# A change to a kernel

A Trainium2 kernel in raw Bass. Each change is traced through the code before it is run; then its result is given, and at the end why.

## The inputs

From the reference program:

~~~python
D_MODEL = 1024
BATCH = 1
SEQ = 512
DEPTH = 1
CHUNK = 64
N_PREV_CHUNKS = 8
BAND_CHUNKS = N_PREV_CHUNKS + 1
N_HEADS = 16
HEAD_DIM = 64
D_ATTN = N_HEADS * HEAD_DIM
D_CONV = D_MODEL
CONV_WIDTH = 3
MAX_REL = 256
D_FF = 4 * D_MODEL
N_BRANCHES = 2
EPS = 1e-6
NEG_INF = -1e30
DEPTH_2 = 2
F32 = jnp.float32
N_MIXERS = 4
GRID_W = 64
MEM_LEN = 256
NORM_EPS = 1e-6
ATT_HEADS = 16
ATT_KV_HEADS = 4
ATT_HEAD_DIM = D_MODEL // ATT_HEADS
ATT_Q_W = ATT_HEADS * ATT_HEAD_DIM
ATT_KV_W = ATT_KV_HEADS * ATT_HEAD_DIM
ROPE_THETA = 10000.0
WINDOW = 128
ATT_BLOCK = 128
NA_ROWS_MAX = 8
NA_COLS = 16
NA_QCOLS = 16
NA_KCOLS = NA_QCOLS + NA_COLS
X_HEADS = 4
X_HEAD_DIM = 128
X_W = X_HEADS * X_HEAD_DIM
HG_KEY_DIM = 128
HG_HEADS = D_MODEL // HG_KEY_DIM
HG_VAL_DIM = D_MODEL // HG_HEADS
HG_W = HG_HEADS * HG_KEY_DIM
HG_CHUNK = 16
SSM_INNER = 2 * D_MODEL
SSM_HEAD_DIM = 64
SSM_HEADS = SSM_INNER // SSM_HEAD_DIM
SSM_GROUPS = 8
SSM_HEADS_PER_GROUP = SSM_HEADS // SSM_GROUPS
def setup_inputs(seed=0):
    out = dict(first_inputs(seed))
    for name, value in second_inputs(seed + 1).items():
        if name != "x":
            out[name + "_2"] = value
    return out
def setup_inputs(seed=0):
    import zlib
    import numpy as np
    out = dict(_drawn_inputs(seed))
    spreads = {}
    factors = {'q_norm_g': 8.0,
     'k_norm_g': 8.0,
     'conv_b': 4.901,
     'b_gate': 8.0,
     'mem_norm_g_2': 4.602,
     'a_sink_2': 8.0,
     'b_lb_logits_2': 60.632,
     'ffn_conv_b_2': 4.283,
     'b_norm_g_2': 8.0}
    for name, (base, spread) in spreads.items():
        noise = np.random.default_rng([zlib.crc32(name.encode()), seed]).standard_normal(out[name].shape)
        drawn = base * np.exp(spread * noise) if base else spread * noise
        out[name] = jnp.asarray(drawn.astype(out[name].dtype))
    for name, factor in factors.items():
        out[name] = (out[name] * factor).astype(out[name].dtype)
    return out
~~~

## The kernel

This version passes the check below. Parts that the changes do not touch are left out, as marked.

~~~python
import itertools
from contextlib import ExitStack
import numpy as np
import concourse.bass as bass
from concourse import mybir
F32 = mybir.dt.float32
F32R = mybir.dt.float32r
ALU = mybir.AluOpType
ACT = mybir.ActivationFunctionType
P = 128
T = 512
D = 1024
DT = D // P
BLOCKS = T // P
# ... lines 15 to 17 left out
RING = 6
SLOT_TILES = 8
BANKS = 4
# ... lines 21 to 24 left out
P_BUFS = 2 * (LOOK + 1)
# ... lines 26 to 28 left out
X_HEADS = 4
FF2 = 2816 // P
HG_HEADS, HG_CHUNK = 8, 16
CHUNKS = T // HG_CHUNK
# ... lines 33 to 69 left out
        self.name, self.cbs, self.kt = name, cbs, kt
        self.first_slot, self.first_cb, self.prev = first_slot, first_cb, prev
        self.slots = cbs * kt // SLOT_TILES
        self.lead = name in LEAD
# ... lines 74 to 80 left out
def place_accumulators(stages, names):
    last, turn = {}, 0
    for name in names:
        st = stages[name]
        st.banks, st.before = [], []
# ... lines 86 to 93 left out
class Order:
    def __init__(self, eng, own):
        self.eng, self.own, self.count, self.last = eng, own, {}, None
    def wait(self):
        if self.last is not None:
            self.eng.wait_ge(*self.last)
    def __call__(self, ins, sem=None):
        sem = self.own if sem is None else sem
        ins.then_inc(sem, 1)
        self.count[sem] = self.count.get(sem, 0) + 1
        self.last = (sem, self.count[sem])
# ... lines 105 to 109 left out
        self.first, self.tiles, self.second = first, tiles, second
    def __getitem__(self, index):
        _, k, cols = index
        return self.first[:, k, cols] if k < self.tiles else self.second[:, k - self.tiles, cols]
class Unit:
    def __init__(self, q, k, width, bias, scale, sink, v, out_part, out_cols, last, dst, heads_bias=None):
        self.q, self.k, self.width, self.bias, self.scale, self.sink = q, k, width, bias, scale, sink
        self.v, self.out_part, self.out_cols, self.last, self.dst = v, out_part, out_cols, last, dst
        self.heads_bias = heads_bias
def build(nc, stream, x_in, mem_in, consts_in, rope_in, params_in, masks_in, ext_in, out):
# ... lines 120 to 122 left out
    for name, cbs, kt in STAGES:
# ... lines 124 to 129 left out
    with ExitStack() as ctx:
        def sem(name):
            return ctx.enter_context(nc.semaphore(name))
        KB = 1024
# ... lines 134 to 136 left out
        w_raw = sb("w_raw", [RING, D], 0)
        w_lo = sb("w_lo", [RING, SLOT_TILES, P], 0, F32R)
        w_hi = sb("w_hi", [RING, SLOT_TILES, P], 24 * KB, F32R)
        x_res = sb("x_res", [DT, T], 48 * KB)
        h_hi = sb("h_hi", [DT, T], 64 * KB, F32R)
        h_lo = sb("h_lo", [DT, T], 80 * KB, F32R)
# ... lines 143 to 148 left out
        small = {}
        for name, n in [("zero", 1), ("k_g8", 1), ("half_gate_b", 16), ("lower", 16), ("one_less", 16), ("less_one", 16), ("eps_d", 1), ("eps_q", 1),
# ... lines 151 to 158 left out
        rope = sb("rope", [2, T], at)
        ffn_tmp = sb("ffn_tmp", [2, T], at)
        at += 4 * KB
        rstd_in = sb("rstd_in", [T], at)
        at += 2 * KB
        arena = at
        assert base + arena + 96 * KB <= nc.sbuf_usable_end, (base + arena + 96 * KB, nc.sbuf_usable_end)
# ... lines 166 to 171 stand in the diff
        qk = ar("qk", [2 * DT, T], 0)
        v_tok1 = ar("v_tok1", [BLOCKS, D], 32)
        o_all = ar("o_all", [DT, T], 0)
        o_lo1 = ar("o_lo1", [DT, T], 0, F32R)
        o_hi1 = ar("o_hi1", [DT, T], 32, F32R)
        y_conv = ar("y_conv", [DT, T], 48)
        y_lo = ar("y_lo", [DT, T], 48, F32R)
# ... lines 179 to 189 left out
        up_hi, up_lo = Joined(x0_hi, 1, h_hi[:, 1:, :]), Joined(x0_lo, 1, h_lo[:, 1:, :])
# ... lines 191 to 194 left out
        o_lo2 = ar("o_lo2", [12, T], 0, F32R)
# ... lines 196 to 204 left out
        hid_hi = ar("hid_hi", [FF2, T], 0, F32R)
        hid_lo = ar("hid_lo", [FF2, T], 44, F32R)
# ... lines 207 to 222 left out
        def const(name, n=P):
            c = CONST_COLS[name]
            return consts[:, c:c + n]
# ... lines 226 to 228 left out
        acc = [ctx.enter_context(nc.psum_tensor(f"acc{i}", [P, T], F32)) for i in range(BANKS)]
        ps_s = [ctx.enter_context(nc.psum_tensor(f"ps_s{i}", [P, T], F32)) for i in range(2)]
        ps_t = ctx.enter_context(nc.psum_tensor("ps_t", [P, T], F32))
        ps_o = ctx.enter_context(nc.psum_tensor("ps_o", [P, T], F32))
# ... lines 233 to 238 left out
        loaded = [sem(f"loaded{i}") for i in range(RING)]
# ... lines 240 to 242 left out
        split_made = sem("split_made")
# ... lines 244 to 247 left out
        banks = [*acc, *ps_s, ps_o]
# ... lines 249 to 252 left out
        h_ready = sem("h_ready")
        x_hi_made = sem("x_hi_made")
# ... lines 255 to 261 left out
        o_ready = sem("o_ready")
        y_ready = sem("y_ready")
        m_ready = sem("m_ready")
        u_ready = sem("u_ready")
        hid_ready = sem("hid_ready")
        x_ready = sem("x_ready")
        sq_ready = sem("sq_ready")
# ... lines 269 to 274 stand in the diff
        hid_made = sem("hid_made")
        hid_hi_made = sem("hid_hi_made")
# ... lines 277 to 283 stand in the diff
        vt_done = sem("vt_done")
        v_ready = sem("v_ready")
        rope_rot = sem("rope_rot")
        rope_done = sem("rope_done")
        s_ready = sem("s_ready")
        s_used = sem("s_used")
        p_ready = sem("p_ready")
# ... lines 291 to 324 left out
        for pair in range(HEADS // 2):
            for t, parity in itertools.product(range(BLOCKS), range(2)):
                h, off = 2 * pair + parity, HEAD_DIM * parity
                cols, last = slice(t * P, (t + 1) * P), parity == 1 and t == BLOCKS - 1
# ... lines 329 to 341 left out
        for layer in range(2):
            for h in range(X_HEADS):
                for t in range(BLOCKS):
                    units_x[layer].append(Unit(
# ... lines 346 to 348 left out
                        dst=o2[:, h + (0 if layer else DT), :]))
# ... lines 350 to 375 left out
        def _(sp):
            sp.dma_start(w_raw[:, 0, :], stream[0]).then_inc(loaded[0], 16)
            for i, part in enumerate(map(slice, X_CUTS[:-1], X_CUTS[1:])):
                sp.dma_start(x_res[:, part, :], x_in[:, part, :]).then_inc(x_loaded[i], 16)
# ... lines 380 to 384 left out
            with sp.Fori(1, n_slots // RING, 1) as it:
                for s in range(RING):
                    sp.wait_ge(slot_done, it * RING + (s + 1 - RING))
                    sp.dma_start(w_raw[:, s, :], stream[bass.ds(it * RING + s, 1)].rearrange("a p n -> p (a n)"))\
                        .then_inc(loaded[s], 16)
            for i in range(0, DT, 2):
                sp.wait_ge(x_ready, 3 * DT + i + 2)
                sp.dma_start(out[:, i:i + 2, :], x_res[:, i:i + 2, :]).then_inc(stored, 16)
            sp.wait_ge(stored, 16 * DT // 2)
        @block.gpsimd
        def _(pool):
            def split(slot):
                s = slot % RING
                pool.wait_ge(loaded[s], 16 * (slot // RING + 1))
# ... lines 399 to 403 left out
                nc.gpsimd.tensor_tensor(lo, raw, f32(hi), ALU.subtract).then_inc(split_made, 1)
            nc.gpsimd.memset(small["zero"][:], 0.0).then_inc(zero_made, 1)
# ... lines 406 to 416 left out
        def _(pe):
            n = {"sq": 0, "y": 0, "rms": 0, "v": 0, "unit": 0, "o": 0, "copied": 0, "h": 0, "x": 0}
            t_free = []
            def out_free():
                if n["copied"]:
                    pe.wait_ge(o_copied, n["copied"])
                if n["o"]:
                    pe.wait_ge(o_taken, n["o"])
# ... lines 425 to 428 left out
            def three_passes(st, ps, s, t, x_hi, x_lo, k, cols):
                hi, lo = w_hi[:, s, t, :], w_lo[:, s, t, :]
                nc.tensor.matmul(ps, hi, x_hi[:, k, 0:cols], start=(k == 0), stop=False)
                nc.tensor.matmul(ps, hi, x_lo[:, k, 0:cols], start=False, stop=False)
                mm = nc.tensor.matmul(ps, lo, x_hi[:, k, 0:cols], start=False, stop=(k == st.kt - 1))
                if t == SLOT_TILES - 1:
                    mm.then_inc(slot_done, 1)
            def bank_free(st, c):
                if st.before[c] is not None:
                    before, i = st.before[c]
                    pe.wait_ge(before.free, i + 1)
                elif st.name == "conv":
                    pe.wait_ge(stages["v1"].free, c + 1)
                elif c == BANKS:
                    pe.wait_ge(s_used, n["unit"])
                    out_free()
            def products(st, c, x_hi, x_lo, ready=None):
                bank_free(st, c)
                for k in range(st.kt):
                    tile = c * st.kt + k
                    if tile % SLOT_TILES == 0:
                        pe.wait_ge(split_made, st.first_slot + tile // SLOT_TILES + 1)
                    if ready is not None:
                        ready(k)
                    three_passes(st, banks[st.banks[c]][:], (st.first_slot + tile // SLOT_TILES) % RING,
                                 tile % SLOT_TILES, x_hi, x_lo, k, T)
            def lead_step(st, k, x_hi, x_lo, cols=T):
                for c in range(BANKS):
                    tile = k * BANKS + c
                    if k == 0:
                        bank_free(st, c)
                    if tile % SLOT_TILES == 0:
# ... lines 461 to 470 stand in the diff
                for tile in range(first, end):
                    c, k = divmod(tile, st.kt)
                    if k == 0:
                        bank_free(st, c)
                    if tile % SLOT_TILES == 0:
                        pe.wait_ge(split_made, st.first_slot + tile // SLOT_TILES + 1)
                    three_passes(st, banks[st.banks[c]][:, 0:cols], (st.first_slot + tile // SLOT_TILES) % RING,
                                 tile % SLOT_TILES, x_hi, x_lo, k, cols)
            def block_at(st, c, x_hi, x_lo):
                block_tiles(st, c * st.kt, (c + 1) * st.kt, x_hi, x_lo)
            def looped(st, body, x_hi, x_lo, ready=None, then=None):
                if st.lead:
                    lead(st, x_hi, x_lo, ready, then)
                else:
                    for j in range(body):
                        products(st, j, x_hi, x_lo, ready if j == 0 else None)
                for c in range(body, st.cbs):
                    block_at(st, c, x_hi, x_lo)
            def waits_for(sem_, first):
                return lambda k: pe.wait_ge(sem_, first + k + 1)
            def sum_square(i, tiles, ones, cols=T, sq=square):
                if i == 0:
                    n["rms"] += 1
                    take_t(rms_ready, n["rms"])
                pe.wait_ge(sq_ready, n["sq"] + 1)
                nc.tensor.matmul(ps_t[:, 0:cols], ones, sq[:, n["sq"] % sq.shape[1], 0:cols],
                                 start=(i == 0), stop=(i == tiles - 1)).then_inc(sq_used, 1)
                n["sq"] += 1
            def input_norm(k):
                for i in [k] if k < 5 else range(5, DT) if k == 5 else []:
                    sum_square(i, DT, const("ones"))
            def summed_norm():
# ... lines 503 to 509 stand in the diff
                    summed_norm()
            def transpose_v(st, c, src, blocks=BLOCKS):
                n["v"] += 1
                take_t(v_ready, n["v"])
                pe.wait_ge(st.free, c + 1)
                for b in range(blocks):
                    mm = nc.tensor.transpose(ps_t[:, b * P:(b + 1) * P], src[:, b * P:(b + 1) * P], const("ident"))
                mm.then_inc(vt_done, 1)
            def rotate(st, i):
                take_t(rope_done, i + 1)
                pe.wait_ge(st.free, i + 1)
                src = q_win[:, i, :] if i < DT else k_win[:, i - DT, :]
                nc.tensor.matmul(ps_t[:], const("rot"), src, start=True, stop=True).then_inc(rope_rot, 1)
            def scores(units, j):
# ... lines 524 to 529 left out
                for b in range(blocks):
                    cols = slice(b * P, (b + 1) * P)
                    for i, u in enumerate(pair):
                        mm = nc.tensor.matmul(ps_s[i][:, cols], u.q, u.k[:, cols], start=True, stop=True)
                        if b == blocks - 1:
                            mm.then_inc(s_ready, 1)
            def attention(units, p, p_t, also, begun=0):
                u0 = n["unit"]
                def turn(i):
# ... lines 539 to 541 left out
                    src = p[:, (u0 + i) % P_BUFS, :]
                    for b in range(u.width // P):
                        mm = nc.tensor.transpose(ps_t[:, b * P:(b + 1) * P], src[:, b * P:(b + 1) * P], const("ident"))
                    mm.then_inc(pt_made, 1)
                def weigh(j):
# ... lines 547 to 553 left out
                    for b, i in order if rows < P else sorted(order, key=lambda at: at[1]):
                        u = pair[i]
                        mm = nc.tensor.matmul(ps_o[u.out_part:u.out_part + rows, u.out_cols[0]:u.out_cols[1]], u.v[b],
                                              p_t[:, (u0 + 2 * j + i) % 2, b * P:(b + 1) * P],
                                              start=(b == 0), stop=(b == blocks - 1))
                        if b == blocks - 1:
                            mm.then_inc(pv_done, 1)
# ... lines 561 to 574 left out
            def tokens(g, x_hi, x_lo, ready, then):
                st = stages[TOKENS[g]]
                for s in range(st.slots):
                    slot = st.first_slot + s
                    pe.wait_ge(split_made, slot + 1)
                    for b in range(BLOCKS):
# ... lines 581 to 583 left out
                        for half in range(2):
# ... lines 585 to 592 left out
                            mm = nc.tensor.matmul(out_, x_hi[:, k, cols], lo, start=False, stop=(k == st.kt - 1))
                        if b == BLOCKS - 1:
                            mm.then_inc(slot_done, 1)
                        elif s == st.slots - 1:
                            mm.then_inc(tok_made, 1)
                        then(s * BLOCKS + b)
            def first_sums(at):
# ... lines 600 to 603 left out
                if at == 13:
                    take_t(rms_tok_made, 1)
                    pe.wait_ge(rms_ready, 1)
                    for b in range(BLOCKS):
                        mm = nc.tensor.transpose(ps_t[:, b * P:(b + 1) * P], rms[:, b * P:(b + 1) * P], const("ident"))
                    mm.then_inc(rms_turned, 1)
            def turn_tokens(g, at):
                if at in (2, 4, 6, 8):
# ... lines 612 to 615 left out
                    for c in range(BANKS):
                        cols = slice(c * P, (c + 1) * P)
                        mm = nc.tensor.transpose(ps_t[:, cols], qk_tok[:, i % 2, cols], const("ident"))
                    mm.then_inc(qk_turned, 1)
# ... lines 620 to 624 left out
            tokens(0, h_hi, h_lo, waits_for(h_ready, 0), first_sums)
            n["h"] += DT
            for g in range(1, 5):
                tokens(g, h_hi, h_lo, None, lambda at, g=g: turn_tokens(g - 1, at))
            tokens(5, h_hi, h_lo, None, first_scores)
            conv_st = stages["conv"]
            attention(units1, probs, probs_t, {
                i: [lambda i=i: block_tiles(conv_st, CONV_TILES * i, CONV_TILES * (i + 1), h_hi, h_lo)] for i in range(len(units1))}, LOOK)
            looped(stages["gate"], 4, h_hi, h_lo)
            st = stages["proj"]
            for c in range(st.cbs):
                if c % 2 == 0:
                    products(st, c, o_hi1, o_lo1, ready=waits_for(o_ready, 0) if c == 0 else None)
                else:
                    products(st, c, y_hi, y_lo, ready=waits_for(y_ready, 0) if c == 1 else None)
            looped(stages["out"], 4, h_hi, h_lo, ready=waits_for(m_ready, 0))
            for half in range(2):
# ... lines 642 to 679 stand in the diff
            plan = lagged(XQ_FIRST, BANKS, 10)
            for c in range(BANKS, XQ_FIRST):
                block_at(st, c, h_hi, h_lo)
                for i in plan[c]:
                    rotate(st, i)
                if 11 <= c <= 12:
                    transpose_v(st, c - 1, v_feat[:, (c - 1) % 2, :])
            pe.wait_ge(rope_ready, 10)
            mem_st = stages["memkv"]
            def mem_sums():
                for i in range(DT):
                    sum_square(i, DT, const("ones"), MEM, mem)
            def mem_lead(k):
                pe.wait_ge(h_ready, 3 * DT + k + 1)
                lead_step(mem_st, k, h_hi, h_lo, MEM)
            also = {i: [] for i in range(len(units_win) + len(units_x[0]))}
            first_xq, end_xq = XQ_FIRST * DT, st.cbs * DT
            for i, a in enumerate(range(first_xq, end_xq, XQ_TILES)):
                also[i].append(lambda a=a: block_tiles(st, a, min(a + XQ_TILES, end_xq), h_hi, h_lo))
# ... lines 699 to 701 left out
            for c in range(BANKS, mem_st.cbs):
                if c % 8 >= 4:
                    also[mem_turn(c) + 1].append(lambda c=c: transpose_v(mem_st, c, normed[:, c % 2, :], MEM // P))
            for i in range(MEM_UNITS):
                first, end = BANKS * DT + mem_cut[i], BANKS * DT + mem_cut[i + 1]
                also[MEM_FIRST + i].append(lambda first=first, end=end: block_tiles(mem_st, first, end, h_hi, h_lo, MEM))
            def mem_ready():
                pe.wait_ge(stages["a_in"].free, stages["a_in"].cbs)
                pe.wait_ge(mem_st.free, mem_st.cbs)
            also[X_FIRST - 2 * LOOK - 1].append(mem_ready)
            out_st = stages["a_out"]
            def out_lead(k):
                pe.wait_ge(o_ready, DT + k + 1)
                lead_step(out_st, k, o_hi2, o_lo2)
            for k, turn_ in enumerate(A_OUT_TURNS):
                also[X_FIRST + turn_].append(lambda k=k: out_lead(k))
            n["h"] += DT
            attention(units_win + units_x[0], probs2, probs2_t, also)
            st = out_st
            for k in range(len(A_OUT_TURNS), st.kt):
                out_lead(k)
# ... lines 723 to 729 stand in the diff
                    first = (X_HEADS + 5 * h) * DT
                    block_tiles(st, first + HEAD_TILES[j], first + HEAD_TILES[j + 1], h_hi, h_lo)
                else:
                    out_lead(2 * j)
                    out_lead(2 * j + 1)
            def out_lead(k):
                pe.wait_ge(o_ready, DT + 12 + k + 1)
                lead_step(stages["b_out"], k, o_hi3, o_lo2)
            first = X_HEADS * DT
            block_tiles(st, first, first + B_IN_TILES, h_hi, h_lo)
            pe.wait_ge(st.free, X_HEADS)
            attention(units_x[1], probs2, probs2_t, {
                i: [lambda a=a: block_tiles(st, first + a, first + min(a + B_IN_TILES, 5 * DT), h_hi, h_lo)]
                for i, a in enumerate(range(B_IN_TILES, 5 * DT, B_IN_TILES))})
            def head_scores(h, part):
                pe.wait_ge(hg_k[min(part, 1)], h + 1)
                qd, key, rest = (hg_qd_f, hg_qd_b), (hg_grow_f, hg_grow_b), hg_in[h % 2][:, 2:4, :]
                def own(d, bank, at):
                    for b in range(BLOCKS):
                        mm = nc.tensor.matmul(bank[:, at + b * P:at + (b + 1) * P], key[d][:, b * P:(b + 1) * P],
                                              qd[d][:, b * P:(b + 1) * P], start=True, stop=True)
                    return mm
                def level(d, i, bank, at):
                    half = HG_CHUNK << i
                    for b in range(BLOCKS):
# ... lines 755 to 760 left out
                        mm = nc.tensor.matmul(bank[:, at + b * P // 2:at + (b + 1) * P // 2], k_, q_, start=True, stop=True)
                    return mm
                if part == 0:
# ... lines 764 to 769 left out
                    mm = level(0, 1, ps_s[1], T // 2)
                else:
                    pe.wait_ge(hg_s, 3 * h + part)
                    if part == 1:
# ... lines 774 to 776 left out
                        mm = level(1, 1, ps_s[1], T // 2)
                    else:
                        mm = own(1, ps_s[0], 0)
                mm.then_inc(hg_st, 1)
            def head_keys(h, d):
                take_t(hg_ke, 2 * h + d + 1)
                for b in range(BLOCKS):
                    mm = nc.tensor.transpose(ps_t[:, b * P:(b + 1) * P], hg_block_k[d][:, b * P:(b + 1) * P], const("ident"))
                mm.then_inc(hg_ket, 1)
            def head_updates(h, d):
# ... lines 787 to 790 left out
                for b in range(BLOCKS - 1):
                    src = b + d
                    mm = nc.tensor.matmul(bank[:, b * P:(b + 1) * P], [hg_ke_f, hg_ke_b][d][:, src, :], hg_v[:, src, :],
                                          start=True, stop=True)
                mm.then_inc(hg_u, 1)
            def head_sum(h):
                take_t(hg_log, h + 1)
                pe.wait_ge(sq_ready, n["sq"] + 1)
                nc.tensor.matmul(ps_t[:], const("ones"), ffn_tmp[:, 0, :], start=True, stop=True).then_inc(sq_used, 1)
                n["sq"] += 1
            def head_out(h):
                pe.wait_ge(hg_chain, h + 1)
                out_free()
                for b in range(BLOCKS):
# ... lines 805 to 810 left out
                    for i, (left, right) in enumerate(parts):
                        mm = nc.tensor.matmul(ps_o[:, cols], left, right, start=(i == 0), stop=(i == len(parts) - 1))
                mm.then_inc(hg_o, 1)
# ... lines 814 to 847 left out
        def _(act):
            n = {"sq": 0, "y": 0, "rms": 0, "unit": 0, "rstd": 0, "x": 0, "next": 0}
            def squared(src, cols=T, sq=square):
                bufs = sq.shape[1]
                if n["sq"] >= bufs:
                    act.wait_ge(sq_used, n["sq"] - bufs + 1)
                nc.scalar.activation(sq[:, n["sq"] % bufs, 0:cols], src, ACT.Square).then_inc(sq_ready, 1)
                n["sq"] += 1
            def post_norm(st, sq=square):
                for i in range(DT):
# ... lines 858 to 864 stand in the diff
                    else:
                        act.wait_ge(slot_done, st.made(i))
                        src = banks[st.banks[i]][:]
                    nc.scalar.activation(sq[:, i % 2, :], src, ACT.Square).then_inc(y_sq, 1)
                n["y"] += 1
                root(n["y"], 1.0 / D, small["eps_d"][:], BLOCKS, summed=y_sum)
            def root(sums, scale, eps, cols=T, dst=rms, summed=sq_used):
                act.wait_ge(summed, sums)
                if n["rms"]:
                    act.wait_ge(rms_used, n["rms"])
                nc.scalar.activation(dst[:, 0:cols], ps_t[:, 0:cols], ACT.Sqrt, scale=scale, bias=eps).then_inc(rms_ready, 1)
# ... lines 876 to 885 stand in the diff
            def attention(units, p, p_t, also, between=None):
                u0 = n["unit"]
                def exps(i):
                    if i >= len(units):
                        return
                    u, b = units[i], (u0 + i) % P_BUFS
# ... lines 892 to 895 left out
                    if u.sink is not None:
                        nc.scalar.activation(small["sink_exp"][:, b:b + 1], u.sink[0], ACT.Exp,
                                             bias=small["neg_max"][:, b:b + 1]).then_inc(sink_ready, 1)
                    if u.last:
                        load_bias(i + 1)
                        load_bias(i + 2)
                def take(i):
# ... lines 903 to 906 left out
                    nc.scalar.activation(p_t[:, b, 0:u.width], ps_t[:, 0:u.width], ACT.Copy).then_inc(pt_ready, 1)
                def load_bias(i):
                    if i >= len(units) or units[i].heads_bias is None or not units[i].heads_bias[1]:
# ... lines 910 to 920 left out
                def out_of(j):
                    if units[2 * j + 1].last:
                        act.wait_ge(pv_done, u0 + 2 * j + 2)
                        nc.scalar.activation(units[2 * j + 1].dst, ps_o[:], ACT.Copy).then_inc(o_copied, 1)
# ... lines 925 to 937 left out
            for part, (first, end) in enumerate(zip(X_CUTS[:-1], X_CUTS[1:])):
# ... lines 939 to 941 left out
                for i in range(first, end):
                    nc.scalar.activation(h_hi[:, i, :], x_res[:, i, :], ACT.Copy, scale=param("norm1_g", i)).then_inc(x_hi_made, 1)
                    squared(x_res[:, i, :])
            root(DT, 1.0 / D, small["eps_d"][:])
            def tok_squares(i):
# ... lines 947 to 949 left out
                nc.scalar.activation(square[:, i % 2, :], token_bank[i][:], ACT.Square).then_inc(tok_square, 1)
# ... lines 951 to 966 left out
            for g in range(4):
                first = BLOCKS * g
# ... lines 969 to 984 left out
            for i in range(DT):
# ... lines 986 to 988 left out
                x_square(i)
# ... lines 990 to 992 left out
            for i in range(2 * HALF):
                t_ = u_tmp[:, i % 2, :]
                act.wait_ge(stages[f"up{i // HALF}"].free, i % HALF + 1)
                nc.scalar.activation(t_, t_, ACT.Square).then_inc(u_squared, 1)
# ... lines 997 to 1003 left out
            def gelus(layer):
                for i in range(FF2):
                    act.wait_ge(conv_ready, layer * FF2 + i + 1)
                    t_ = ffn_tmp[:, i % 2, :]
                    nc.scalar.activation(t_, t_, ACT.Gelu_apprx_tanh).then_inc(gelu_ready, 1)
                    act.wait_ge(hid_made, layer * FF2 + i + 1)
                    nc.scalar.activation(hid_hi[:, i, :], t_, ACT.Copy).then_inc(hid_hi_made, 1)
            def next_input(gain, summed=True):
                first = DT * n["next"]
                n["next"] += 1
                for i in range(DT):
# ... lines 1015 to 1021 stand in the diff
                    x_root()
                else:
                    root(n["sq"], 1.0 / D, small["eps_d"][:])
            for i in range(DT):
                act.wait_ge(stages["down1"].free, i + 1)
                x_half(i, lambda i: param("norm_g", i))
                x_square(i)
            x_root()
            def mem_squares(tiles):
                for i in tiles:
                    act.wait_ge(h_ready, 3 * DT + i + 1)
                    squared(mem[:, i, :], MEM, mem)
            also = {MEM_INPUT + 1 + i // 2: lambda i=i: mem_squares([i, i + 1]) for i in range(0, DT, 2)}
            also[MEM_SUMS] = lambda: root(n["sq"], 1.0 / D, small["eps_d"][:], MEM)
            attention(units_win + units_x[0], probs2, probs2_t, also)
            post_norm(stages["a_out"])
            next_input(lambda i: param("norm_g", 16 + i))
            gelus(0)
            post_norm(stages["ffn_out0"], sq=ffn_tmp)
# ... lines 1041 to 1044 left out
            def head_act(h, j, func, done):
                if 0 <= h < HG_HEADS:
                    act.wait_ge(st.free, X_HEADS + 5 * h + j + 1)
                    t_ = hg_in[h % 2][:, j, :]
                    nc.scalar.activation(t_, t_, func).then_inc(done, 1)
# ... lines 1050 to 1057 left out
            def head_root():
                act.wait_ge(sq_used, n["sq"])
                if n["rstd"]:
                    act.wait_ge(hg_normed, n["rstd"])
                nc.scalar.activation(ffn_tmp[:, 1, :], ps_t[:], ACT.Ln, scale=1.0 / P, bias=small["eps_v"][:]).then_inc(hg_log, 1)
                n["rstd"] += 1
                act.wait_ge(hg_log, n["rstd"])
                nc.scalar.activation(ffn_tmp[:, 1, :], ffn_tmp[:, 1, :], ACT.Exp, scale=-0.5).then_inc(hg_rstd, 1)
            def head_keys(h, d):
# ... lines 1067 to 1069 left out
                nc.scalar.activation([hg_ke_f, hg_ke_b][d][:].rearrange("p b n -> p (b n)"), ps_t[:], ACT.Copy).then_inc(hg_ke, 1)
# ... lines 1071 to 1080 left out
            def head_rest(h, d):
                act.wait_ge(hg_rest, 2 * h + d + 1)
                end, near, rest = (end_f, end_b)[d][:, 1:CHUNKS + 1], (near_f, near_b)[d][:], hg_in[h % 2][:, 2 + d, :]
                nc.scalar.activation(small["decay_" + "fb"[d]][:], end, ACT.Exp)
                nc.scalar.activation(near, near, ACT.Exp)
                nc.scalar.activation(rest, rest, ACT.Exp).then_inc(hg_rest_exp, 1)
# ... lines 1087 to 1089 left out
            for h in range(HG_HEADS):
                for d in range(2):
                    i = 8 * d + h
                    f_ = hg_in[h % 2][:, 2 + d, :]
                    act.wait_ge(hg_key[d], h + 1)
                    nc.scalar.activation(f_, f_, ACT.Ln, scale=small["one_less"][:, i:i + 1],
                                         bias=small["lower"][:, i:i + 1]).then_inc(hg_ln, 1)
                for d, (qd, grow) in enumerate([(hg_qd_f, hg_grow_f), (hg_qd_b, hg_grow_b)]):
                    act.wait_ge(hg_cum, 2 * h + d + 1)
                    b_ = hg_in[h % 2][:, 2 + d, :]
# ... lines 1100 to 1110 stand in the diff
                head_in(h + 1)
                head_keys(h, 1)
                head_forget(h + 1)
            head_square(HG_HEADS - 1)
            head_root()
            post_norm(stages["b_out"])
            next_input(lambda i: param("norm_g", 48 + i))
            gelus(1)
            post_norm(stages["ffn_out1"], sq=ffn_tmp)
        @block.vector
        def _(dve):
            step = Order(dve, dve_own)
            n = {"y": 0, "rms": 0, "v": 0, "unit": 0, "sink": 0, "o": 0, "x": 0, "x_hi": DT}
            def split(src, hi, lo, sem_, gain=None):
                step.wait()
                if gain is None:
                    step(nc.vector.tensor_copy(hi, src))
                    step.wait()
                    step(nc.vector.tensor_tensor(lo, src, f32(hi), ALU.subtract), sem_)
                else:
                    step(nc.vector.tensor_scalar(hi, src, gain, None, ALU.mult))
                    step.wait()
                    step(nc.vector.scalar_tensor_tensor(lo, src, gain, f32(hi), ALU.mult, ALU.subtract), sem_)
            def invert_rms(dst, src=rms, cols=T):
                n["rms"] += 1
                dve.wait_ge(rms_ready, n["rms"])
                step.wait()
                step(nc.vector.reciprocal(dst[:, 0:cols], src[:, 0:cols]), rms_used)
            def layer_input(src, gain, cols=T, tiles=range(DT)):
                for i in tiles:
                    split(src[:, i, 0:cols], h_hi[:, i, 0:cols], h_lo[:, i, 0:cols], h_ready, gain(i))
            def x_rest(i, gain, dst=None, part=None):
                n["x_hi"] += 1
                dve.wait_ge(x_hi_made, n["x_hi"])
                step.wait()
                step(nc.vector.scalar_tensor_tensor(h_lo[:, i, :] if dst is None else dst, x_res[:, i, :], gain(i),
                                                    f32(h_hi[:, i, :] if part is None else part), ALU.mult, ALU.subtract), h_ready)
            def x_sum(i):
# ... lines 1149 to 1166 stand in the diff
                    step(nc.vector.scalar_tensor_tensor(normed[:, i % 2, :], y_all[:, i, :], gain(i), ps_o[:], ALU.mult, ALU.mult),
                         o_taken if i == DT - 1 else None)
                def rest(i):
                    if next_gain is not None:
                        x_rest(i, next_gain)
                scaled_y(0)
                for i in range(DT):
                    step.wait()
                    step(nc.vector.tensor_tensor(x_res[:, i, :], x_res[:, i, :], normed[:, i % 2, :], ALU.add), x_ready)
# ... lines 1176 to 1189 stand in the diff
                        dve.wait_ge(y_sq, DT * n["y"] + i)
                        step.wait()
                        if i == 1:
# ... lines 1193 to 1198 stand in the diff
                dve.wait_ge(slot_done, st.made(c))
                step.wait()
                src, by = banks[st.banks[c]][:, 0:cols], rstd_in[:, 0:cols]
                if factor is None:
                    step(nc.vector.tensor_tensor(dst, src, by, ALU.mult), st.free)
                else:
                    step(nc.vector.scalar_tensor_tensor(dst, src, factor, by, ALU.mult, ALU.mult), st.free)
# ... lines 1206 to 1209 left out
            def tok_v(dst):
# ... lines 1211 to 1213 left out
                blocks = dst.shape[1]
                step(nc.vector.tensor_copy(dst, ps_t[:, 0:blocks * P].rearrange("p (b n) -> p b n", n=P)), v_ready)
            def attention(units, p, also):
                u0 = n["unit"]
                def top(i):
                    u, b = units[i], (u0 + i) % P_BUFS
                    dve.wait_ge(s_ready, u0 + i + 1)
                    if u.heads_bias is not None and u.heads_bias[1]:
# ... lines 1222 to 1226 left out
                    step(nc.vector.tensor_tensor_reduce(p[:, b, 0:u.width], ps_s[(u0 + i) % 2][:, 0:u.width], u.bias, -u.scale,
                                                        3e38 if u.sink is None else u.sink[1], ALU.add, ALU.min,
# ... lines 1229 to 1266 left out
            for part, (first, end) in enumerate(zip(X_CUTS[:-1], X_CUTS[1:])):
                dve.wait_ge(x_loaded[part], 16)
                for i in range(first, end):
                    dve.wait_ge(x_hi_made, i + 1)
# ... lines 1271 to 1321 left out
            for g in range(4):
                first = BLOCKS * g
# ... lines 1324 to 1423 left out
            def conv_mlp(layer, next_gain, summed=True):
# ... lines 1425 to 1437 left out
                def hidden(i):
                    up, t_ = hid_tmp[:, i, :], ffn_tmp[:, i % 2, :]
                    scaled(st, 2 * i + 1, up)
                    dve.wait_ge(gelu_ready, layer * FF2 + i + 1)
                    step.wait()
                    step(nc.vector.tensor_tensor(t_, up, t_, ALU.mult), hid_made)
                def hidden_rest(i):
                    dve.wait_ge(hid_hi_made, layer * FF2 + i + 1)
# ... lines 1446 to 1465 left out
            for c in range(XQ_FIRST):
# ... lines 1467 to 1473 left out
                for i in plan.get(c, []):
                    dst = q_win[:, i, :] if i < DT else k_win[:, i - DT, :]
# ... lines 1476 to 1487 left out
            def mem_block(c):
                layer, j = divmod(c, 8)
# ... lines 1490 to 1493 left out
            def mem_tokens(c):
                layer, j = divmod(c, 8)
# ... lines 1496 to 1540 left out
            def head_states(h):
                for d, state in enumerate([hg_state_f, hg_state_b]):
# ... lines 1543 to 1545 left out
                    for i in range(BLOCKS - 1):
                        b = BLOCKS - 2 - i if d else i
                        done = hg_chain if d and i == BLOCKS - 2 else None
# ... lines 1549 to 1589 left out
            def decayed(dst, src, d, side, level, half, done=None):
                by = near_of(d, side, level)
                if half is None:
                    src, dst, by = by_chunk(src), by_chunk(dst), by.unsqueeze(2).to_broadcast([P, CHUNKS, HG_CHUNK])
                else:
                    m = 2 << level
                    pick = lambda ap: ap.rearrange("p (s x c t) -> p s x c t", x=2, c=m, t=HG_CHUNK)[:, :, half]
                    src = pick(src)
                    dst = pick(dst) if side else dst.rearrange("p (s c t) -> p s c t", c=m, t=HG_CHUNK)
# ... lines 1599 to 1620 left out
            def head_scores(h, part):
                dve.wait_ge(hg_st, 3 * h + part + 1)
                into = [hg_s_f, hg_s_b]
                def keep(d, level, bank, at, done=None):
                    m = MASK_COLS["fb"[d] + str(level)]
                    mask = masks[:, m:m + (P if level == 0 else P // 2)]
                    if level == 0:
                        dst = into[d][:]
                        dims = [P, BLOCKS, P]
                        src = bank[:, at:at + T].rearrange("p (b n) -> p b n", n=P)
                        mask = mask.unsqueeze(1).to_broadcast(dims)
                    else:
                        half = HG_CHUNK << (level - 1)
                        spans = P // half // 2
                        dst = into[d][:].rearrange("p b (s x t) -> p b s x t", x=2, t=half)[:, :, :, 1 - d, :]
                        src = bank[:, at:at + T // 2].rearrange("p (b s t) -> p b s t", b=BLOCKS, t=half)
# ... lines 1637 to 1726 left out
def layout(a):
# ... lines 1728 to 1735 left out
    cols = np.concatenate([np.arange(h * HEAD_DIM, (h + 1) * HEAD_DIM) for h in perm])
# ... lines 1737 to 1748 left out
    tiles = np.concatenate([np.asarray(o).reshape(-1, P, P) for o in order])
    at = 0
    for name, cbs, kt in STAGES:
        if name in LEAD:
            lead = tiles[at:at + BANKS * kt]
# ... lines 1754 to 1777 left out
~~~

## The check

Each version is built for the chip and then run in the instruction-level simulator with its race detector on. The run must end, and the outputs must be finite and agree with the reference within bounds. A version can fail by a data race, a semaphore race, a deadlock, NaN or inf, wrong values, a read of memory that it has not written, or a refusal by the build. The simulator fills memory that was never written with NaN and refuses most reads of bytes that still belong to an earlier tile.

## Change 1, to the kernel above

~~~diff
--- before.py
+++ after.py
@@ -166,6 +166,7 @@
         def ar(name, shape, kb, dtype=F32):
             return sb(name, shape, arena + int(kb * KB), dtype)
         square = ar("square", [2, T], 70)
+        x_squares = ar("x_squares", [DT, T], 0)
         rms = ar("rms", [T], 74)
         rstd = ar("rstd", [T], 56)
         normed = ar("normed", [2, T], 76)
@@ -269,6 +270,7 @@
         sq_used = sem("sq_used")
         x_sq = sem("x_sq")
         x_sq_used = sem("x_sq_used")
+        x_total = sem("x_total")
         x_summed = sem("x_summed")
         u_squared = sem("u_squared")
         u_hi_made = sem("u_hi_made")
@@ -277,7 +279,6 @@
         y_sq = sem("y_sq")
         y_sq_used = sem("y_sq_used")
         y_sum = sem("y_sum")
-        y_diag = sem("y_diag")
         y_rstd = sem("y_rstd")
         rms_ready = sem("rms_ready")
         rms_used = sem("rms_used")
@@ -461,10 +462,25 @@
                         pe.wait_ge(split_made, st.first_slot + tile // SLOT_TILES + 1)
                     three_passes(st, banks[st.banks[c]][:, 0:cols], (st.first_slot + tile // SLOT_TILES) % RING,
                                  tile % SLOT_TILES, x_hi, x_lo, k, cols)
-            def lead(st, x_hi, x_lo, ready, then=None):
+            def lead_first(st, x_hi, x_lo, halves, ready):
+                pe.wait_ge(split_made, st.first_slot + 1)
+                pe.wait_ge(x_hi_made, DT * halves + 1)
+                s = st.first_slot % RING
+                for c in range(BANKS):
+                    bank_free(st, c)
+                    ps = banks[st.banks[c]][:]
+                    nc.tensor.matmul(ps, w_hi[:, s, c, :], x_hi[:, 0, :], start=True, stop=False)
+                    nc.tensor.matmul(ps, w_lo[:, s, c, :], x_hi[:, 0, :], start=False, stop=False)
+                ready(0)
+                for c in range(BANKS):
+                    nc.tensor.matmul(banks[st.banks[c]][:], w_hi[:, s, c, :], x_lo[:, 0, :], start=False, stop=False)
+            def lead(st, x_hi, x_lo, ready, then=None, halves=None):
                 for k in range(st.kt):
-                    ready(k)
-                    lead_step(st, k, x_hi, x_lo)
+                    if k == 0 and halves is not None:
+                        lead_first(st, x_hi, x_lo, halves, ready)
+                    else:
+                        ready(k)
+                        lead_step(st, k, x_hi, x_lo)
                     if then is not None:
                         then(k)
             def block_tiles(st, first, end, x_hi, x_lo, cols=T):
@@ -503,7 +519,7 @@
                 n["rms"] += 1
                 n["x"] += 1
                 take_t(rms_ready, n["rms"])
-                pe.wait_ge(x_sq_used, DT * n["x"])
+                pe.wait_ge(x_total, n["x"])
                 nc.tensor.matmul(ps_t[:], const("ones"), rstd_in[:], start=True, stop=True).then_inc(x_summed, 1)
             def early_norm(k):
                 if k == 3:
@@ -642,38 +658,51 @@
                 looped(stages[f"up{half}"], 4, up_hi, up_lo, ready=waits_for(h_ready, n["h"]), then=early_norm)
                 looped(stages[f"down{half}"], 4, u_hi, u_lo, ready=waits_for(u_ready, half * HALF))
             n["h"] += DT
-            def post_norm():
+            def square_sums(src, last):
+                for b in range(BLOCKS):
+                    mm = nc.tensor.matmul(ps_t[:, b:b + 1], src[:, b * P:(b + 1) * P], const("ones")[:, 0:1],
+                                          start=False, stop=last and b == BLOCKS - 1)
+                return mm
+            def last_block(st, x_hi, x_lo, sq):
+                tiles = st.cbs * st.kt
+                block_tiles(st, tiles - st.kt, tiles - 3, x_hi, x_lo)
                 n["rms"] += 1
                 n["y"] += 1
                 take_t(rms_ready, n["rms"])
-                pe.wait_ge(y_sq_used, DT * n["y"])
+                pe.wait_ge(y_sq_used, (DT - 1) * n["y"])
+                nc.tensor.matmul(ps_t[:, 0:BLOCKS], const("ones"), small["zero"][:].to_broadcast([P, BLOCKS]), start=True, stop=False)
+                square_sums(rstd_in, False)
+                block_tiles(st, tiles - 3, tiles, x_hi, x_lo)
+                pe.wait_ge(y_sq, DT * n["y"])
+                square_sums(sq[:, (DT - 1) % 2, :], True).then_inc(y_sum, 1)
+                out_free()
+                pe.wait_ge(rms_used, n["rms"])
                 for b in range(BLOCKS):
-                    mm = nc.tensor.matmul(ps_t[:, b:b + 1], rstd_in[:, b * P:(b + 1) * P], const("ones")[:, 0:1],
+                    mm = nc.tensor.matmul(ps_o[:, b * P:(b + 1) * P], rstd[:, b:b + 1].to_broadcast([P, P]), const("ident"),
                                           start=True, stop=True)
-                mm.then_inc(y_sum, 1)
-                out_free()
-                pe.wait_ge(y_diag, n["y"])
-                nc.tensor.matmul(ps_o[:], const("ones"), normed[:, 1, :], start=True, stop=True).then_inc(y_rstd, 1)
+                mm.then_inc(y_rstd, 1)
                 n["o"] += 1
             def conv_mlp(layer):
                 st = stages[f"ffn_in{layer}"]
-                lead(st, h_hi, h_lo, waits_for(h_ready, n["h"]))
-                for c in range(BANKS, st.cbs):
+                lead(st, h_hi, h_lo, waits_for(h_ready, n["h"]), halves=3 + 2 * layer)
+                block_at(st, BANKS, h_hi, h_lo)
+                block_tiles(st, (BANKS + 1) * DT, (BANKS + 1) * DT + DT // 2, h_hi, h_lo)
+                summed_norm()
+                block_tiles(st, (BANKS + 1) * DT + DT // 2, (BANKS + 2) * DT, h_hi, h_lo)
+                for c in range(BANKS + 2, st.cbs):
                     block_at(st, c, h_hi, h_lo)
-                    if c == BANKS:
-                        summed_norm()
                 n["h"] += DT
                 st = stages[f"ffn_out{layer}"]
-                for c in range(st.cbs):
+                for c in range(st.cbs - 1):
                     if c == 0:
                         products(st, 0, hid_hi, hid_lo, ready=waits_for(hid_ready, layer * FF2))
                     else:
                         block_at(st, c, hid_hi, hid_lo)
-                post_norm()
+                last_block(st, hid_hi, hid_lo, ffn_tmp)
             def mixer_out(st, x_hi):
-                for c in range(BANKS, st.cbs):
+                for c in range(BANKS, st.cbs - 1):
                     block_at(st, c, x_hi, o_lo2)
-                post_norm()
+                last_block(st, x_hi, o_lo2, square)
             st = stages["a_in"]
             lead(st, h_hi, h_lo, waits_for(h_ready, n["h"]), early_norm)
             n["h"] += DT
@@ -723,7 +752,7 @@
             mixer_out(st, o_hi2)
             conv_mlp(0)
             st = stages["b_in"]
-            lead(st, h_hi, h_lo, waits_for(h_ready, n["h"]), input_norm)
+            lead(st, h_hi, h_lo, waits_for(h_ready, n["h"]), input_norm, halves=4)
             n["h"] += DT
             def head_in(h, j):
                 if h < HG_HEADS:
@@ -858,7 +887,7 @@
                     if i < 2:
                         act.wait_ge(sq_used, n["sq"])
                     else:
-                        act.wait_ge(y_sq_used, DT * n["y"] + i - 1)
+                        act.wait_ge(y_sq_used, (DT - 1) * n["y"] + i - 1)
                     if i < DT - 1:
                         act.wait_ge(st.free, i + 1)
                         src = y_all[:, i, :]
@@ -876,10 +905,12 @@
                 n["rms"] += 1
             def x_half(i, gain, dst=None):
                 nc.scalar.activation(h_hi[:, i, :] if dst is None else dst, x_res[:, i, :], ACT.Copy, scale=gain(i)).then_inc(x_hi_made, 1)
-            def x_square(i):
-                if n["x"] >= 2:
-                    act.wait_ge(x_sq_used, n["x"] - 1)
-                nc.scalar.activation(square[:, n["x"] % 2, :], x_res[:, i, :], ACT.Square).then_inc(x_sq, 1)
+            def x_square(i, dst=None):
+                if dst is None:
+                    if i >= 2:
+                        act.wait_ge(x_sq_used, (DT - 1) * (n["x"] // DT) + i - 1)
+                    dst = square[:, i % 2, :]
+                nc.scalar.activation(dst, x_res[:, i, :], ACT.Square).then_inc(x_sq, 1)
                 n["x"] += 1
             def x_root():
                 root(n["x"] // DT, 1.0 / D, small["eps_d"][:], summed=x_summed)
@@ -1015,7 +1046,7 @@
                     act.wait_ge(x_ready, first + i + 1)
                     x_half(i, gain)
                     if summed:
-                        x_square(i)
+                        x_square(i, x_squares[:, i, :])
                     else:
                         squared(x_res[:, i, :])
                 if summed:
@@ -1100,11 +1131,11 @@
                     nc.scalar.activation(qd[:], b_, ACT.Exp).then_inc(hg_exp, 1)
                     nc.scalar.activation(grow[:], b_, ACT.Exp, scale=-1.0).then_inc(hg_exp, 1)
                 head_rest(h, 0)
+                head_rest(h, 1)
                 if h:
                     head_square(h - 1)
                 act.wait_ge(vt_done, v0 + h + 1)
                 nc.scalar.activation(hg_v[:].rearrange("p b n -> p (b n)"), ps_t[:], ACT.Copy).then_inc(v_ready, 1)
-                head_rest(h, 1)
                 if h:
                     head_root()
                 head_keys(h, 0)
@@ -1149,18 +1180,24 @@
                 n["x"] += 1
                 dve.wait_ge(x_sq, n["x"])
                 step.wait()
+                done = x_sq_used if i < DT - 1 else x_total
                 if i == 0:
-                    step(nc.vector.tensor_copy(rstd_in[:], square[:, 0, :]), x_sq_used)
+                    step(nc.vector.tensor_copy(rstd_in[:], square[:, 0, :]), done)
                 else:
-                    step(nc.vector.tensor_tensor(rstd_in[:], rstd_in[:], square[:, i % 2, :], ALU.add), x_sq_used)
+                    step(nc.vector.tensor_tensor(rstd_in[:], rstd_in[:], square[:, i % 2, :], ALU.add), done)
+            def x_sums():
+                for i in range(1, DT):
+                    dve.wait_ge(x_sq, n["x"] + i + 1)
+                    step.wait()
+                    first = x_squares[:, 0, :] if i == 1 else rstd_in[:]
+                    step(nc.vector.tensor_tensor(rstd_in[:], first, x_squares[:, i, :], ALU.add), x_total if i == DT - 1 else None)
+                n["x"] += DT
             def add_norm(gain, next_gain=None, summed=True):
                 n["y"] += 1
-                invert_rms(rstd, cols=BLOCKS)
-                step.wait()
-                dims = [P, BLOCKS, P]
-                step(nc.vector.tensor_tensor(normed[:, 1, :].rearrange("p (b n) -> p b n", n=P),
-                                             const("ident").unsqueeze(1).to_broadcast(dims),
-                                             rstd[:, 0:BLOCKS].unsqueeze(2).to_broadcast(dims), ALU.mult), y_diag)
+                n["rms"] += 1
+                dve.wait_ge(rms_ready, n["rms"])
+                step.wait()
+                step(nc.vector.reciprocal(rstd[:, 0:BLOCKS], rms[:, 0:BLOCKS]), rms_used)
                 dve.wait_ge(y_rstd, n["y"])
                 def scaled_y(i):
                     step.wait()
@@ -1176,14 +1213,14 @@
                     if i < DT - 1:
                         scaled_y(i + 1)
                     rest(i)
-                    if next_gain is not None and summed:
-                        x_sum(i)
+                if next_gain is not None and summed:
+                    x_sums()
             def take(st, c, dst):
                 dve.wait_ge(slot_done, st.made(c))
                 step.wait()
                 step(nc.vector.tensor_copy(dst, banks[st.banks[c]][:]), st.free)
             def take_y(st, sq):
-                for i in range(DT + 1):
+                for i in range(DT):
                     if i < DT - 1:
                         take(st, i, y_all[:, i, :])
                     if i:
@@ -1193,6 +1230,7 @@
                             step(nc.vector.tensor_copy(rstd_in[:], sq[:, 0, :]), y_sq_used)
                         else:
                             step(nc.vector.tensor_tensor(rstd_in[:], rstd_in[:], sq[:, (i - 1) % 2, :], ALU.add), y_sq_used)
+                dve.wait_ge(y_sq, DT * (n["y"] + 1))
                 take(st, DT - 1, y_all[:, DT - 1, :])
             def scaled(st, c, dst, factor=None):
                 cols = dst.shape[-1]
~~~

### Trace

1. The hunks in order.
 - `x_squares`, [8,512] F32, 16 KiB at arena 0. New semaphore `x_total`; `y_diag` dropped.
 - PE `lead_first` and a `halves` argument on `lead`: four lead banks, `w_hi`/`w_lo` tiles 0 to 3, `x_hi_made`.
 - PE `summed_norm` waits `x_total`.
 - PE `post_norm` becomes `square_sums` and `last_block` (`ps_t`, `ps_o`, `rstd`, `rstd_in`, `small["zero"]`, `y_sq`, `rms_used`). `conv_mlp` moves `summed_norm` into block 5.
 - b_in gets `halves=4`.
 - ACT: 7 counts of `y_sq_used` per round; `x_square` takes a destination and waits differently; `next_input` uses `x_squares`; `head_rest(h, 1)` moves earlier.
 - DVE: `x_sum` signals 7 `x_sq_used` and one `x_total`; new `x_sums`; `add_norm` drops the diagonal; `take_y` makes 8 trips and adds a `y_sq` wait.

2. `x_squares` covers arena 0 to 16 KiB, over `o_lo2` (0 to 24) and `hid_hi` (0 to 44). It adds no space, since 96 KiB are already reserved. Does ACT overwrite `o_lo2` while PE reads it? ACT writes after `x_ready`, which DVE raises after `y_rstd`, raised by a matmul behind every a_out or b_out matmul. The Trainium skill (TensorE page) says matmuls start and end in program order. Closed.

3. Could `y_all` lie in those 16 KiB? Its declaration is left out. In ffn_out, DVE stores blocks 0 to 6 in `y_all` while PE still reads `hid_hi` (0 to 44) and `hid_lo` (44 to 88) for later blocks. With only 96 KiB in the arena, 16 KiB of `y_all` cannot stand there without touching the hid buffers, so it lies outside 0 to 16. Any value kept across `conv_mlp` is outside too, because `hid_hi` fills that range.

4. When is `x_squares` overwritten? ACT writes `hid_hi[0]` after `hid_made`, and DVE issues that after `x_sums`, each `step` preceded by `step.wait()`. `x_sums` at i=1 waits `x_sq` at n+2, so tiles 0 and 1 exist; i=7 waits n+8. It then adds 8 to `n["x"]`. Tile 0 is first named at i=1, after its write. Closed.

5. `x_sq_used` now gains 7 in each `x_sum` round and none in an `x_sums` round. Does the wait `(DT - 1) * (n["x"] // DT) + i - 1` survive that? The printed `x_square(i)` calls without `dst` are the loop near line 988 and the down1 loop, both before any `next_input`. Round 0, i=2: wait 1, square tile 0 read. Round 1, i=2: wait 8; i=7: wait 13, tile 5 read (7+6). Trips 0 and 1 have no wait and lean on the previous `x_root`: `x_summed` follows PE's `x_total` wait, which follows all eight reads. The round 0 `x_root` itself is in left-out lines. `x_total` rises once per round, and PE waits for its round number. Closed as far as printed.

6. `x_hi_made` in `lead_first`: 8 from norm1, 8 before up, 8 from down1, so the input made after a_out starts at 24. `halves=3` waits 25. After ffn_out0 it is 33 (`halves=4`), after b_out 41 (`3 + 2*1`). All name tile 0 exactly.

7. The matmuls of `lead_first`: each bank gets hi·hi with start, lo·hi, then hi·lo after `ready(0)`. These are the same three products. Tiles 0 to 3 owe no `slot_done`; tile 7 comes in `lead_step` with k=1 and signals. `split_made` at first_slot+1 covers both k. Each start clears only its own bank. Closed.

8. `take_y` now: trips i=1 to 7 consume sq tiles 0 to 6, raising `y_sq_used` by 7. ACT at i=7 waits 7n+6, so tile 5, in the same half of `sq`, was read. Then DVE waits `y_sq` at 8(n+1) before copying block 7, so ACT and DVE do not read that bank together. The PSUM page makes such a pair a collision, and this wait avoids it.

9. Can PE hang in `last_block` on `y_sq_used`? It needs block 6 copied, hence `slot_done` past block 6. With kt 22: block 6 ends at tile 154, its slot at 160, and PE has issued through 172. With kt 12: 84, slot end 88, issued through 92. The slot is finished in every case. The later `y_sq` wait needs ACT's block 7 square, which needs only the last slot, already issued. No cycle.

10. `ps_t` sums. The first matmul writes zeros to columns 0 to 3 with start, clearing the bank's bits and then setting those columns. The PSUM page says later matmuls without start add where the bit is set; the next four add `rstd_in` sums. Last-block matmuls use other banks, and the final four add tile 7. No other user comes between, as `take_t` precedes and `root` waits `y_sum`. Adding 0 leaves the value right. The last matmul carries stop.

11. Who writes `small["zero"]` before PE reads it? Pool's memset with `zero_made`, at the head of its program. PE has since waited on `split_made`, which Pool raises on its compute instructions behind that memset, and the waiters on `zero_made` stand in left-out lines. No printed line shows a gap. The step 0 moving operand is an ordinary free-dimension pattern.

12. `rstd[:, b:b+1].to_broadcast([P, P])` as stationary with `ident` moving gives out[m,n] = rstd[n,b], the row wanted at columns b*128+n. `wait_ge(rms_used, n["rms"])`: ACT's `root` itself waits `rms_used` for the roots before it, so one increment exists per root, and DVE's reciprocal carries it. `rstd` at 56 and `rms` at 74 lie in `hid_lo`, but both are written after `y_sum`, when PE is done with hid. DVE touches nothing there again before `y_rstd`. Closed.

13. `rstd_in`: PE reads it in `square_sums` and DVE rewrites it in `x_sums` after `y_rstd`. `sq` tile 1 is read by PE before `y_sum`, and ACT's `root` waits for that. Closed.

14. `conv_mlp` starts block 5 before `summed_norm`. Would its bank wait for a block that DVE scales only after that norm? `banks` has seven entries and the c == `BANKS` wait clears both `ps_s` and `ps_o`, which fits blocks 4 to 6 on fresh banks. The placement lines are left out.

15. `head_rest(h, 1)` now precedes `head_square` and the `hg_v` copy. It waits `hg_rest` at 2h+2. A cycle would need DVE to wait for `v_ready` or the square first; those DVE lines are left out. Its operands are side 1's own arrays, distinct from `hg_v`.

16. Weighing: no printed line gives a failure. The riskiest new access is `x_squares` over `o_lo2` and `hid_hi`, closed by `y_rstd` before and `hid_made` after. What remains is the unseen bank placement and DVE head order, both possible deadlocks. The forecast is a pass.

Verdict before the run: it passes the check (chance of passing: 80 in 100).

### Result

The version passed the check.

## Why change 1 passed

A near version read memory that it had not written, or went out of bounds:

~~~text
RuntimeError: Attempt to read data for sbuf tensor h_hi_53 (id: 10) accessed memory that's potentially conflicting with
  - y_all_126 (line 136, 
~~~

From that version to this one:

~~~diff
--- before.py
+++ after.py
@@ -685,5 +685,5 @@
             def conv_mlp(layer):
                 st = stages[f"ffn_in{layer}"]
-                lead(st, h_hi, h_lo, waits_for(h_ready, n["h"]), halves=2 + 2 * layer)
+                lead(st, h_hi, h_lo, waits_for(h_ready, n["h"]), halves=3 + 2 * layer)
                 block_at(st, BANKS, h_hi, h_lo)
                 block_tiles(st, (BANKS + 1) * DT, (BANKS + 1) * DT + DT // 2, h_hi, h_lo)
@@ -753,5 +753,5 @@
             conv_mlp(0)
             st = stages["b_in"]
-            lead(st, h_hi, h_lo, waits_for(h_ready, n["h"]), input_norm, halves=3)
+            lead(st, h_hi, h_lo, waits_for(h_ready, n["h"]), input_norm, halves=4)
             n["h"] += DT
             def head_in(h, j):
~~~

The change splits the first lead step. `lead_first` multiplies the hi tile before `ready(0)`, so the old `h_ready` wait no longer covers that read. Its only cover is `pe.wait_ge(x_hi_made, DT * halves + 1)`, and the multiplier must name the right round.

Three rounds of eight come before the one that follows a_out: norm1, the input to up, and the loop after down1. The call `halves=3 + 2 * layer` therefore waits for 25 in layer 0, b_in's `halves=4` for 33, and layer 1 for 41. Each value is first reached when ACT's `x_half(0, gain)` has written tile 0 of that round.

The near version had `2 + 2 * layer` and 3, which wait for 17, 25 and 33. Each was already met by the round before. PE could then read `h_hi[:, 0, :]` while those bytes still held `y_all`. The message names exactly that pair, `h_hi_53` against `y_all_126`, so the two buffers share memory. It does not say which call failed; layer 0 is likely, being the first.

In this version ACT writes the tile after `x_ready`, and DVE raises the first count of a round after `scaled_y(0)` has read tile 0 of `y_all`. Where `y_all` lies against `h_hi` is not printed. The rule that decides the case comes from the code's counts and from the message: a cumulative wait protects a tile only if its value cannot be met by an earlier round.

The trace in hindsight. The forecast was right. Step 6 decided it: 24 increments before the input made after a_out, then 25, 33 and 41, each recounted and correct. Step 16 ranked `x_squares` as the riskiest access, while the near run shows the early `h_hi` read was at least as exposed. Step 3 placed `y_all` outside arena 0 to 16; the message agrees and adds what no step saw, that `y_all` shares bytes with `h_hi`. The middle eight of step 6 rest on left-out lines, and so does the round after ffn_out0 that the values 33 and 41 count. Steps 11, 14 and 15 rested on left-out lines too (the waiters on `zero_made`, the bank placement, the DVE head order). The pass settles these doubts for the simulator only; no run on a chip is shown.

To carry over. When a change moves a read ahead of its old wait and guards it with a cumulative semaphore, count every earlier round of increments and check that the new value is first reached by this round's write, above all where the buffer shares memory with another.
